# A change to a kernel

A Trainium2 kernel in raw Bass. Each change is traced through the code before it is run; then its result is given, and at the end why.

## The inputs

From the reference program:

~~~python
D_MODEL = 1024
BATCH = 1
SEQ = 512
DEPTH = 2
DEC_BATCH = 8
DEC_SEQ = 4
PAST_LEN = 4096
PAGE_SIZE = 128
N_MIXERS = 2
N_LRU = (DEPTH + 1) // 2
N_GDN = DEPTH // 2
CONV_W = 4
LRU_WIDTH = D_MODEL
LRU_BLOCKS = 4
LRU_BW = LRU_WIDTH // LRU_BLOCKS
LRU_C = 8.0
GDN_HEADS = 8
GDN_DK = 128
GDN_DV = 128
GDN_QK = GDN_HEADS * GDN_DK
GDN_VW = GDN_HEADS * GDN_DV
GDN_CONV_DIM = 2 * GDN_QK + GDN_VW
GDN_IN_DIM = GDN_CONV_DIM + GDN_VW + 2 * GDN_HEADS
GDN_CHUNK = 64
MEM_LEN = 256
XA_HEADS = 4
XA_HD = D_MODEL // XA_HEADS
D_FF = 3 * D_MODEL
N_EXPERTS = 8
TOP_K = 2
D_FF_EXPERT = D_FF // 2
DN_ALPHA = (2 * DEPTH) ** 0.25
DN_BETA = (8 * DEPTH) ** -0.25
LN_EPS = 1e-5
RMS_EPS = 1e-6
kernel_name = "hybrid_rglru_gdn_memxattn_decode_step"
~~~

The reference program's inputs, by name, type and shape:

~~~text
x_prompt: float32 [1, 512, 1024]
x_sample: float32 [8, 4, 1024]
mem_prompt: float32 [1, 256, 1024]
state_lru_h: float32 [1, 8, 1024]
state_lru_conv: float32 [1, 8, 3, 1024]
state_gdn_s: float32 [1, 8, 8, 128, 128]
state_gdn_conv: float32 [1, 8, 3, 3072]
cache_mem_k: float32 [2, 8, 256, 4, 256]
cache_mem_v: float32 [2, 8, 256, 4, 256]
ln_g: float32 [2, 3, 1024]
ln_b: float32 [2, 3, 1024]
xa_wq: float32 [2, 1024, 1024]
xa_wk: float32 [2, 1024, 1024]
xa_wv: float32 [2, 1024, 1024]
xa_wo: float32 [2, 1024, 1024]
lru_w_in: float32 [1, 1024, 2048]
lru_conv_w: float32 [1, 4, 1024]
lru_conv_b: float32 [1, 1024]
lru_gate_w: float32 [1, 4, 256, 512]
lru_gate_b: float32 [1, 4, 512]
lru_lambda: float32 [1, 1024]
lru_w_out: float32 [1, 1024, 1024]
gdn_w_in: float32 [1, 1024, 4112]
gdn_conv_w: float32 [1, 4, 3072]
gdn_a_log: float32 [1, 8]
gdn_dt_bias: float32 [1, 8]
gdn_norm_g: float32 [1, 128]
gdn_w_out: float32 [1, 1024, 1024]
ffn_w_gu: float32 [1, 1024, 6144]
ffn_w_down: float32 [1, 3072, 1024]
moe_router: float32 [1, 1024, 8]
moe_w_gu: float32 [1, 8, 1024, 3072]
moe_w_down: float32 [1, 8, 1536, 1024]
~~~

## The kernel

This version passes the check below. Parts that the changes do not touch are left out, as marked.

~~~python
import concourse.bass as bass
from concourse import mybir
from contextlib import ExitStack
P = 128
D, KT = 1024, 8
TP, NB, TS = 512, 8, 4
NS = NB * TS
T = TP + NS
HT = T // 2
CW, HIST = 4, 3
EXTP = HIST + TP
SEG = HIST + TS
# ... lines 13 to 18 left out
NE, FF, FT = 8, 1536, 12
HALVES = 2
KV1_AT = {0: (0, 4), 1: (4, 8), 2: (8, 12), 3: (12, 16)}
LEVELS = 7
SLEVELS = 2
CAP = 192
CAPS = (208, 192, 168, 160, 144, 136, 128, 128)
# ... lines 26 to 31 stand in the diff
ALPHA = float((2 * NL) ** 0.25)
LRU_C = 8.0
RAW, SPLIT, PIECES = 4, 2, 4
# ... lines 35 to 39 left out
for _r in range(NE):
    _n = 16 * (2 if CAPS[_r] > P else 1)
# ... lines 42 to 59 left out
class Serial:
    def __init__(self, eng, sem):
        self.eng, self.sem, self.base, self.k, self.total = eng, sem, 0, 0, 0
    def __call__(self, ins, sem=None, val=None):
        if sem is None:
# ... lines 65 to 67 left out
            self.eng.wait_ge(self.sem, self.base + self.k)
# ... lines 69 to 71 left out
def repeat(eng, n, body, chain=None, inner=None):
# ... lines 73 to 78 left out
    start, before = chain.base + chain.k, chain.total
    chain.base, chain.k = start, 0
# ... lines 81 to 84 left out
    if n > 1:
        with eng.Fori(1, n) as i:
            chain.base, chain.k = start + i * length, 0
            body(i)
    chain.base, chain.k, chain.total = start + n * length, 0, before + n * length
def ge(eng, sem, val):
    if isinstance(val, int) and val <= 0:
        return
    eng.wait_ge(sem, val)
def trunk(nc, I, O):
    F, R = mybir.dt.float32, mybir.dt.float32r
    ALU, ACT, AX = mybir.AluOpType, mybir.ActivationFunctionType, mybir.AxisListType
    MUL, ADD, SUB = ALU.mult, ALU.add, ALU.subtract
    ds = bass.ds
    with ExitStack() as ctx:
        def sb(name, shape, dt=F):
            return ctx.enter_context(nc.sbuf_tensor(name, shape, dt))
        def sem(name):
# ... lines 103 to 108 stand in the diff
        raw = sb("raw", [P, RAW, KT, P])
        wh = sb("wh", [P, SPLIT, KT, P], R)
        wl = sb("wl", [P, SPLIT, KT, P], R)
        par = sb("par", [P, NPAR])
        tab = sb("tab", [P, NTAB])
        at_h = nc.sbuf_base
        hh = sb("hh", [P, FT, T], R)
# ... lines 116 to 126 stand in the diff
            at = [0]
            def take(*shape):
                n = 1
                for s in shape:
# ... lines 131 to 134 left out
                if len(shape) == 2:
                    v = v.rearrange("p (a b) -> p a b", b=shape[1])
                if len(shape) == 3:
                    v = v.rearrange("p (a b c) -> p a b c", b=shape[1], c=shape[2])
# ... lines 139 to 151 left out
        w_in = [sem(f"w_in{j}") for j in range(RAW)]
        w_split = sem("w_split")
        w_used = sem("w_used")
# ... lines 155 to 161 left out
        lru_ext, lru_conv = sem("lru_ext"), sem("lru_conv")
        lru_gate_full, lru_gate_ev = sem("lru_gate_full"), sem("lru_gate_ev")
        lru_gelu, lru_act, lru_dve, lru_y, lru_yh = (sem("lru_gelu"), sem("lru_act"), sem("lru_dve"),
# ... lines 165 to 181 left out
        r_pe, r_act, r_dve = sem("r_pe"), sem("r_act"), sem("r_dve")
        LOGITS, RANKS, TURNED = 1, 2, 3
        TRIANGLE, EXPONENT = 1, 2
        LOADED, DIFFERENCE, CHOSEN, ORDER, COUNTED, SLOTTED, GATES = 1, 2, 3, 4, 5, 6, 7
        r_row, g_in = sem("r_row"), sem("g_in")
        row_st = sem("row_st")
# ... lines 188 to 193 stand in the diff
                                                      sem("c_rstd"), sem("c_norm"), sem("c_tr"), sem("c_ev"))
        act_chain2, dve_chain2 = sem("act_chain2"), sem("dve_chain2")
        b_pe = sem("b_pe")
# ... lines 197 to 228 left out
        S_O = [S_Q[0] + 8, None]
# ... lines 230 to 237 left out
        S_MOE = S_O[1] + 8
        W_MOE = W_Q1 + 16
# ... lines 240 to 247 left out
        tk = carve(room=WORK - KT * MEM)
# ... lines 249 to 256 left out
        tk = carve()
# ... lines 258 to 270 left out
        own = bass.AP(A_own.tensor, A_own.offset, [A_own.ap[0], [NB * NS, KT], [NS + TS, NB], [1, TS]])
        crossed = ps[:, 3, 0:2 * P].rearrange("p (a h t) -> p h a t", a=2, h=XH)
        high, low = (v[:, :, TP:T].rearrange("p (h a) t -> p h a t", a=2) for v in (xh, xl))
        tk = carve()
# ... lines 275 to 278 left out
        R_over = tk(1).bitcast(mybir.dt.int32)
        R_sel, R_cum, R_sl, R_tmp = tk(NT + 1, 8), tk(NT + 1, 8), tk(NT, 8), tk(NT, 8)
        R_limit, R_base, R_key, R_km, R_kf, R_start, R_ov = tk(8), tk(8), tk(8), tk(8), tk(8), tk(8), tk(8)
        R_ki = tk(8).bitcast(mybir.dt.uint32)
        R_perm, R_pb = tk(NE, 8), tk(NE, 8)
        R_mix, R_gp = tk(NT, NE * 8), tk(NT, NE)
# ... lines 285 to 292 stand in the diff
        tk = carve(moe_x, 2 * KT * T)
        Y_in = [(tk(D), tk(D)) for _ in range(NC)] + [(M_in[0][:, 0, :], M_in[0][:, 1, :])]
        tk = carve()
# ... lines 296 to 307 left out
        tk = carve(flat(x), KT * T)
        G_qkv = [tk(3, T) for _ in range(2)]
        G_z = [tk(T), tk(T), z2]
        tk = carve(moe_h[:, S0:S0 + 4 * T], 4 * T)
        G_kd, G_t, G_vn, G_svn = [tk(NT, P) for _ in range(2)], tk(NC, P), tk(2, P), tk(P)
        tk = carve(moe_h[:, S1:S1 + 4 * T], 4 * T)
# ... lines 314 to 321 left out
        tk = carve()
# ... lines 323 to 325 left out
        def _(sp):
            def load(t, offset, shift, lo=0, hi=RAW):
                for j in range(lo, hi):
# ... lines 329 to 332 left out
                    sp.dma_start(raw[:, j:j + 1, :, :], I["weights"][ds(t * RAW + (j + shift), 1)].rearrange(
                        "o p (k c) -> p o k c", k=KT)).then_inc(w_in[j], 16)
# ... lines 335 to 340 left out
            def cache(l):
                for i in range(RING, PAIRS):
                    sp.wait_ge(c_used, PAIRS * l + i - RING + 1)
                    sp.dma_start(A_ring[i % RING], I["cache"][l, 2 * i:2 * i + 2].rearrange("i p c -> p i c")).then_inc(
                        c_in[i % RING], 16)
            load(0, None, W_KV0)
            sp.wait_ge(w_in[0], 16)
            sp.dma_start(x[:, :, :], I["xT"]).then_inc(ld_x, 16)
            turns(S_KV0[1], RAW, None, None, W_KV0 + 4)
            turns(S_LRU[0], 2 * RAW, None, 8, W_LRU)
            turns(S_KV0[2], RAW, 8, None, W_KV0 + 8)
            turns(S_LRU[2], RAW, None, None, W_LRU + 8)
            turns(S_LRU[3], RAW, 12, None, W_LRU + 12)
            turns(S_KV0[3], RAW, 12, None, W_KV0 + 12)
            turns(S_LOUT, 8, None, 16, W_LOUT)
            turns(S_KV1[0], 4, 16, None, W_KV1)
            for l in range(NL):
                d = (20, 32)[l]
                turns(S_Q[l], 8, None, d, W_Q0 if l == 0 else W_Q1)
                turns(S_O[l], RAW, d, d, (W_Q0 if l == 0 else W_Q1) + 8)
                cache(l)
                turns(S_O[l] + RAW, RAW, d, d, (W_Q0 if l == 0 else W_Q1) + 8 + RAW)
                if l == 0:
                    turns(S_KV1[1], 4, 20, None, W_KV1 + 4)
                    turns(S_FFN, HALVES * 36, None, 24, W_FFN)
                    turns(S_KV1[2], 4, 24, None, W_KV1 + 8)
# ... lines 367 to 380 stand in the diff
            nc.gpsimd.memset(flat(lnsq)[:, 0:D], 0.0).then_inc(zeroed, 1)
            pool.wait_ge(ld_tab, 16)
            one_col = tc("ones", 0, 1).to_broadcast((P, KT * P // PIECES))
            def split(t, first, offset):
                for j in range(RAW):
                    pool.wait_ge(w_in[j], t * 16 + 16)
                    ge(pool, w_used, t * RAW + (j + 1 - SPLIT - (first if j < SPLIT else 0)))
                    h1, l1, r1 = wh[:, j % SPLIT], wl[:, j % SPLIT], raw[:, j]
                    for q in range(PIECES):
                        k0, k1 = q * KT // PIECES, (q + 1) * KT // PIECES
                        nc.gpsimd.tensor_tensor(flat(h1[:, k0:k1]), flat(r1[:, k0:k1]), one_col, MUL).then_inc(pool_hi, 1)
                    for q in range(PIECES):
                        k0, k1 = q * KT // PIECES, (q + 1) * KT // PIECES
                        pool.wait_ge(pool_hi, PIECES * t * RAW + (PIECES * (j - offset) + q + 1))
                        low = nc.gpsimd.tensor_tensor(flat(l1[:, k0:k1]), flat(r1[:, k0:k1]), flat(h1[:, k0:k1]).bitcast(F), SUB)
                    low.then_inc(w_split, 1)
            def turns(slot, n, first, offset):
# ... lines 398 to 409 left out
            pool.wait_ge(r_dve, COUNTED)
            over = pool.value_load(R_over[0:1, 0:1], min_val=0, max_val=1)
            with pool.If(over > 0):
                turns(S_MOE, NE * 36, 0, 32)
            with pool.Else():
                pool.wait_ge(zero_st, 16 * ZEROS)
                pool.wait_ge(r_dve, SLOTTED)
# ... lines 417 to 424 left out
                def fetch(r):
                    c, b = CAPS[r], BASE[r]
                    if r >= 2:
                        pool.wait_ge(m_x, r - 1)
# ... lines 429 to 444 stand in the diff
                    for m in range(2):
                        nc.gpsimd.indirect_dma_start(
                            out=Y_in[tt][m][0:n, :], out_offset=None, in_=rows_y,
                            in_offset=bass.IndirectOffsetOnAxis(ap=R_slot[0:n, m, tt:tt + 1], axis=0)).then_inc(c_in_y[tt], 16)
            pool.end_ifs()
        @nc_block.tensor
        def _(pe):
            mm = nc.tensor.matmul
            def lin_steps(slot, direct, par_, i, ah, al, fresh=None, per=6, signals=(ln_xh, ln_xl)):
                pe.wait_ge(w_split, slot + (1 - direct))
                c = 0
                for n, (w, a) in enumerate(((wh, ah), (wl, ah), (wh, al))):
                    for k in range(KT):
                        if fresh is not None and n != 1:
                            pe.wait_ge(signals[n // 2], fresh + k + 1)
                        for h in range(2):
# ... lines 461 to 463 left out
                            if c == 6 * KT:
                                last.then_inc(w_used, 1)
                            if c % per == 0:
                                yield
            def opening(slot, direct, ah, al, tiles, signals):
                parts = ((wh, ah), (wl, ah), (wh, al))
                for s in range(2):
                    pe.wait_ge(w_split, slot + s + (1 - direct))
# ... lines 472 to 481 left out
                for s in range(2):
# ... lines 483 to 489 left out
                    last.then_inc(w_used, 1)
# ... lines 491 to 493 left out
            def linear(slot, direct, ah, al, freed, base, fresh=None, opened=False):
# ... lines 495 to 502 left out
                for s in range(2 if opened or fresh is not None else 0, 8):
                    if s >= 2:
                        pe.wait_ge(freed, base + s - 1)
# ... lines 506 to 536 left out
            def kv(l, lo, hi):
                if lo == 12 * l:
                    pe.wait_ge(mem_in, 16 if l == 0 else 64)
                for t in range(lo, hi):
                    if l == 0 and 8 <= t < 12 and t % 4 < 2:
                        pe.wait_ge(lru_gelu, 2 + t % 4 + 1)
                    elif l == 0 and t >= 12 and t % 4 < 2:
                        pe.wait_ge(lru_gelu, 6 + t % 4 + 1)
                    elif t >= 2:
                        pe.wait_ge(kv_ev, 16 * l + t - 1)
                    slot = kv_at(l, t)
                    pe.wait_ge(w_in[slot % RAW], 16 * (slot // RAW + 1))
# ... lines 549 to 557 left out
                    last.then_inc(w_used, 1)
# ... lines 559 to 634 left out
            def experts(n, slot, direct, e0, first_ln):
                def one(e):
                    e36, e12, e8 = e * 36 + slot, (e + e0) * FT, (e + e0) * KT
# ... lines 638 to 662 left out
                    pe.wait_ge(f_hl, e12 + (FT - 1))
                    def down(g):
                        for q in range(4 * FT):
# ... lines 666 to 669 left out
                            if q == FT - 1:
                                pe.wait_ge(f_hl, e12 + FT)
# ... lines 672 to 678 left out
                            if k == KT - 1:
                                last.then_inc(w_used, 1)
# ... lines 681 to 695 left out
            def lru_rec(b):
                for j in range(2):
                    if b % 2 == 0:
                        pe.wait_ge(kv_ev, 2 * b + 7 + j)
                    else:
                        pe.wait_ge(lru_gelu, 2 * (b - 1) + j + 1)
                    lin_tile(S_LRU[b] + j, 8 + 4 * (b // 2), j, j, xh, xl, fresh=0 if b == 0 and j == 0 else None,
                             signals=(x_split_h, x_split_l))
            def lru_gel(b):
                for j in range(2):
                    pe.wait_ge(lru_ext, 2 * b + j + 1)
                    lin_tile(S_LRU[b] + 2 + j, 8 + 4 * (b // 2), j, j, xh, xl)
            def lru_gates(b):
                pe.wait_ge(lru_gw_in, 16 * (b + 1))
                pe.wait_ge(lru_conv, 2 * b + 2)
                for g in range(4):
# ... lines 712 to 716 left out
                    last.then_inc(lru_gate_full, 1)
# ... lines 718 to 741 left out
            first = project(0, fresh=KT * 2)
# ... lines 743 to 945 left out
            pe.wait_ge(r_dve, LOADED)
            turn_tokens(EARLY, EARLY + 4)
            pe.wait_ge(r_act, TRIANGLE)
            pe.wait_ge(r_dve, CHOSEN)
# ... lines 950 to 952 left out
            def expert_rows(r):
                c = CAPS[r]
                pe.wait_ge(m_in[r % 2], IN_BY[r])
                if r:
                    pe.wait_ge(m_ye, KT * (r - 1))
                for k in range(KT):
                    o = (k % 2) * CMAX
                    last = nc.tensor.transpose(ps[:, 4 + k // 2, o:o + P], M_in[r % 2][:, 0, k * P:(k + 1) * P], ident)
                    if c > P:
                        last = nc.tensor.transpose(ps[:, 4 + k // 2, o + c - P:o + c], M_in[r % 2][:, 1, k * P:(k + 1) * P], ident)
                last.then_inc(m_x, 1)
            def turn(r, d):
                c = CAPS[r]
                pe.wait_ge(m_yt, KT * r + d + 1)
# ... lines 967 to 994 stand in the diff
                    if k == 0:
# ... lines 996 to 1003 stand in the diff
                        turn(r, d - 1)
            pe.wait_ge(r_dve, COUNTED)
            over = pe.value_load(R_over[0:1, 0:1], min_val=0, max_val=1)
            with pe.If(over > 0):
                pe.wait_ge(r_dve, GATES)
# ... lines 1009 to 1012 left out
                experts(NE, S_MOE, 32, HALVES, 5)
                pe.wait_ge(f_y, KT * (HALVES + NE))
                last_norm(5)
# ... lines 1016 to 1022 stand in the diff
                    pe.wait_ge(c_norm, tt + 1)
                    for hf in range(2):
# ... lines 1025 to 1031 left out
            pe.end_ifs()
        @nc_block.scalar
        def _(act):
            A = nc.scalar.activation
            s = Serial(act, act_chain)
            act.dma_start(A_mem, I["memT"].rearrange("p (a b) -> p a b", b=MEM)).then_inc(mem_in, 16)
            act.wait_ge(mem_in, 16)
            act.dma_start(tab[:, :], I["tables"]).then_inc(ld_tab, 16)
            act.dma_start(par[:, :], I["params"]).then_inc(ld_par, 16)
# ... lines 1041 to 1043 left out
            def kv(l, t):
                act.wait_ge(w_used, kv_at(l, t) + 1)
# ... lines 1046 to 1063 left out
            for i in range(ZEROS):
                n = min(P, ROWS - i * P)
                act.dma_start(rows_x[i * P:i * P + n, :], flat(lnsq)[0:n, 0:D]).then_inc(zero_st, 16)
# ... lines 1067 to 1123 left out
            def piece(l, i):
                act.dma_start(A_ring[i], I["cache"][l, 2 * i:2 * i + 2].rearrange("i p c -> p i c")).then_inc(c_in[i], 16)
            def attention(l):
                for t in range(8):
                    act.wait_ge(w_used, S_Q[l] + t + 1)
# ... lines 1129 to 1157 left out
            def experts(n, slot, e0, gated):
                def one(e):
                    e36, e12 = e * 36 + slot, (e + e0) * FT
                    def up(g):
                        for j in range(2):
                            act.wait_ge(w_used, e36 + g * 4 + (2 * j + 1))
                            ge(act, f_h, e12 + g * 2 + (j - 1))
                            s(A(two(F_s[:, j, :]), pair(2 * j), ACT.Silu), f_silu, e12 + g * 2 + (j + 1))
                            act.wait_ge(f_h, e12 + g * 2 + (j + 1))
# ... lines 1167 to 1172 left out
            def ext(b):
                for j in range(2):
                    act.wait_ge(w_used, S_LRU[b] + j + 1)
# ... lines 1176 to 1181 left out
            def gelu(b):
                for j in range(2):
                    act.wait_ge(w_used, S_LRU[b] + 2 + j + 1)
                    ge(act, lru_y, 2 * (b - 2) + j + 1)
                    s(A(two(L_gel[:, 2 * (b % 2) + j, :]), pair(j), ACT.Gelu_apprx_tanh), lru_gelu, 2 * b + j + 1)
            def sigmoid(b):
                ge(act, lru_dve, 6 * (b - 1) + 6)
                for g in range(4):
                    act.wait_ge(lru_gate_full, 4 * b + g + 1)
# ... lines 1191 to 1195 left out
            def decays(b):
                for j in range(2):
                    act.wait_ge(lru_dve, 6 * b + j + 1)
                    s(A(L_a[:, j, :], L_r[:, j, :], ACT.Exp, scale=-1.0))
                    s(A(L_t[:, j, :], L_r[:, j, :], ACT.Tanh), lru_act, 4 * b + j + 1)
            def root(b, j):
                act.wait_ge(lru_dve, 6 * b + j + 3)
                s(A(L_t[:, j, :], L_t[:, j, :], ACT.Sqrt), lru_act, 4 * b + j + 3)
            def high_part(b, j):
                act.wait_ge(lru_dve, 6 * b + j + 5)
# ... lines 1206 to 1233 left out
            act.dma_start(O["lru_conv"], L_cst).then_inc(out_done, 16)
# ... lines 1235 to 1238 left out
            act.wait_ge(w_used, S_LOUT + 8)
# ... lines 1240 to 1257 left out
            def ext(h, j):
                act.wait_ge(w_used, S_GDN + 4 * h + j + 1)
# ... lines 1260 to 1271 left out
            def gate_z(h):
                act.wait_ge(w_used, S_GDN + 4 * h + 4)
                ge(act, d_on, h - 2)
                s(A(two(G_z[h % 3]), pair(0), ACT.Silu), d_z, h + 1)
            def rows(h):
                ge(act, d_at, h)
                for r, dst in enumerate((G_gc, G_be)):
                    act.dma_start(dst, I["scratch"][r, h:h + 1, :].to_broadcast((P, T))).then_inc(d_row, 16)
            def history(h):
                ge(act, d_conv, 3 * (h - 1) + 1)
                act.dma_start(G_hist, I["gdn_hist"][h].rearrange("p (a b) -> p a b", a=3)).then_inc(d_hist, 16)
# ... lines 1283 to 1302 left out
            def state_in(h):
                ge(act, d_sout, 32 * h)
                act.dma_start(G_s0, I["gdn_s0"][h].rearrange("p (a b) -> p a b", a=NB)).then_inc(d_s0, 16)
# ... lines 1306 to 1326 left out
            for r in range(2):
                act.dma_start(I["scratch"][r], B_r[r][0:GH, :]).then_inc(row_st, 16)
# ... lines 1329 to 1414 left out
            act.dma_start(A_mem, I["memT"].rearrange("p (a b) -> p a b", b=MEM)).then_inc(mem_in, 16)
# ... lines 1416 to 1418 left out
            act.wait_ge(w_used, S_GOUT + 8)
# ... lines 1420 to 1426 left out
            for i in range(2 * NT):
                hf, tt = divmod(i, NT)
                w = P if tt < NC else NS
                act.wait_ge(t_tr, i + 1)
                s(A(T_x[0:w, tt, 512 * hf:512 * hf + 512], ps[0:w, TBANK[i], :], ACT.Copy), t_h, i + 1)
            act.wait_ge(r_dve, DIFFERENCE)
            s(A(R_w[:, :, 0:1], R_w[:, :, 0:1], ACT.Exp), r_act, EXPONENT)
# ... lines 1434 to 1441 stand in the diff
                act.wait_ge(w_used, S_MOE + r * 36 + 24 + ((d + 1) * FT + KT - 1) // KT)
                if d >= 2:
                    act.wait_ge(m_tr, r * KT + d - 1)
                elif r:
                    act.wait_ge(m_tr, (r - 1) * KT + KT - 1 + d)
                s(A(M_yt[:, d % 2, 0:CAPS[r]], ps[:, 2 + d % 2, 0:CAPS[r]], ACT.Copy), m_yt, r * KT + d + 1)
            def expert(r):
# ... lines 1449 to 1460 stand in the diff
                n = P if tt < NC else NS
                for hf in range(2):
# ... lines 1463 to 1469 left out
            with act.If(over > 0):
                for k in range(KT):
                    s(A(xh[:, k, :], x[:, k, :], ACT.Copy), ln_xh, KT * (NLN - 2) + k + 1)
                act.wait_ge(r_row, 2)
                act.dma_start(I["scratch"][0], R_row[0:NE, :]).then_inc(row_st, 16)
                act.wait_ge(row_st, 48)
                def gate_row(e, first):
                    if not first:
                        act.wait_ge(f_h, (e + HALVES) * FT)
                    act.dma_start(F_g, I["scratch"][0, ds(e, 1), :].to_broadcast((P, T))).then_inc(g_in, 16)
                def one(e):
                    gate_row(e, isinstance(e, int))
                    e36, e12 = e * 36 + S_MOE, (e + HALVES) * FT
                    def up(g):
                        for j in range(2):
                            act.wait_ge(w_used, e36 + g * 4 + (2 * j + 1))
                            ge(act, f_h, e12 + g * 2 + (j - 1))
                            s(A(two(F_s[:, j, :]), pair(2 * j), ACT.Silu), f_silu, e12 + g * 2 + (j + 1))
                            act.wait_ge(f_h, e12 + g * 2 + (j + 1))
                            s(A(hh[:, ds(g * 2 + j, 1), :], F_h[:, j:j + 1, :], ACT.Copy), f_hh, e12 + g * 2 + (j + 1))
                    repeat(act, FT // 2, up, s, passed)
                repeat(act, NE, one, s)
# ... lines 1492 to 1500 stand in the diff
                    act.wait_ge(c_stat, tt + 1)
                    s(A(C_rs[0:n, tt, :], C_mv[0:n, tt, 1:2], ACT.Ln, bias=pc("eps5")[0:n, :]))
# ... lines 1503 to 1506 left out
            act.end_ifs()
        @nc_block.vector
        def _(dve):
            V = nc.vector
            s = Serial(dve, dve_chain)
            def split_low(dst, src, hi, sm, val):
                s(V.tensor_tensor(dst, src, hi.bitcast(F), SUB), sm, val)
# ... lines 1514 to 1549 left out
            def add_square(t, n):
                if t:
                    dve.wait_ge(z_pw, KT * n + t + 1)
                    add = V.tensor_tensor(lnsq[:, 1, :], lnsq[:, 1, :], lnr[:, :], ADD)
                    s(add, *((z_acc, (KT - 2) * n + t) if t < KT - 1 else (z_sq, n + 1)))
            def residual(slot, n):
                done = (0, 1, 1, 2, 3)[n]
                for t in range(8):
                    if n == 3:
                        s(V.tensor_tensor(x[:, t, :], xh[:, t, :].bitcast(F), xl[:, t, :].bitcast(F), ADD))
                    dve.wait_ge(w_used, slot + t + 1)
# ... lines 1561 to 1593 left out
            def experts(n, slot, e0, gated, n_ln):
                def one(e):
                    e36, e12, e8 = e * 36 + slot, (e + e0) * FT, (e + e0) * KT
                    if gated:
                        dve.wait_ge(g_in, e * 16 + 16)
                    def up(g):
                        for j in range(2):
                            dve.wait_ge(w_used, e36 + g * 4 + (2 * j + 2))
                            dve.wait_ge(f_silu, e12 + g * 2 + (j + 1))
# ... lines 1603 to 1605 left out
                            dve.wait_ge(f_hh, e12 + g * 2 + (j + 1))
# ... lines 1607 to 1609 left out
                    first = isinstance(e, int) and e == 0
                    for d in range(KT):
                        dve.wait_ge(w_used, e36 + (24 + ((d + 1) * FT + KT - 1) // KT))
# ... lines 1613 to 1660 left out
            def lru_convolve(b):
# ... lines 1662 to 1664 left out
                for j in range(2):
                    k = 2 * b + j
                    dve.wait_ge(lru_ext, 2 * b + j + 1)
# ... lines 1668 to 1674 left out
            def lru(b):
                for j in range(2):
                    dve.wait_ge(lru_gate_ev, 4 * b + j + 1)
                    s(V.tensor_scalar(L_r[:, j, :], L_r[:, j, :], L_sp[:, 0, 2 * b + j:2 * b + j + 1], None, MUL),
                      lru_dve, 6 * b + j + 1)
                for j in range(2):
                    dve.wait_ge(lru_gate_ev, 4 * b + j + 3)
                    s(V.tensor_tensor(L_i[:, j, :], L_i[:, j, :], L_rec[:, b % 2, j, :], MUL))
                for j in range(2):
                    dve.wait_ge(lru_act, 4 * b + j + 1)
                    s(V.tensor_tensor(L_b[:, j, :], L_a[:, j, :], L_a[:, j, :], MUL))
                    s(V.scalar_tensor_tensor(L_t[:, j, :], L_b[:, j, :], 1.0, L_t[:, j, :], ADD, MUL), lru_dve, 6 * b + j + 3)
                for j in range(2):
# ... lines 1688 to 1693 left out
                    dve.wait_ge(lru_act, 4 * b + j + 3)
# ... lines 1695 to 1699 left out
                    dve.wait_ge(lru_gelu, 2 * b + j + 1)
# ... lines 1701 to 1751 left out
            def weights(h):
# ... lines 1753 to 1902 left out
            dve.wait_ge(w_used, S_O[1] + 1)
# ... lines 1904 to 1938 left out
            s(V.tensor_reduce(R_start, R_pb, AX.X, ADD))
            s(V.tensor_tensor(R_sl[:, 0:NC, :], ps[:, 4, 0:NC * 8].rearrange("p (a b) -> p a b", b=8),
                              R_start.unsqueeze(1).to_broadcast((P, NC, 8)), ADD))
            s(V.tensor_tensor(R_sl[0:NS, NC, :], ps[0:NS, 4, NC * 8:NT * 8], R_start[0:NS, :], ADD))
            for m, src in ((0, R_g), (1, R_o)):
                s(V.tensor_tensor(R_tmp, R_sl, src, MUL))
                s(V.tensor_reduce(R_at[:, m, :], R_tmp, AX.X, ADD))
            s(V.tensor_copy(R_slot, R_at), r_dve, SLOTTED)
            dve.wait_ge(r_act, EXPONENT)
            s(V.tensor_scalar(R_w[:, :, 1:2], R_w[:, :, 0:1], 1.0, None, ADD))
            s(V.reciprocal(R_w[:, :, 1:2], R_w[:, :, 1:2]))
            s(V.tensor_tensor(R_w[:, :, 0:1], R_w[:, :, 0:1], R_w[:, :, 1:2], MUL))
            def turned(r, d):
                n = 2 if CAPS[r] > P else 1
                dve.wait_ge(m_tr, r * KT + d + 1)
                if d == 0 and r:
                    dve.wait_ge(m_out, OUT_BY[r - 1])
# ... lines 1956 to 1969 stand in the diff
                    dve.wait_ge(ln_xh, KT * (NLN - 2) + k + 1)
                    split_low(xl[:, k, :], x[:, k, :], xh[:, k, :], ln_xl, KT * (NLN - 2) + k + 1)
                for m, dst in ((0, R_g), (1, R_o)):
                    s(V.tensor_tensor(dst, dst, R_w[:, :, 1 - m:2 - m].to_broadcast((P, NT, NE)), MUL))
                s(V.tensor_tensor(R_g, R_g, R_o, ADD))
# ... lines 1975 to 1978 left out
                s(V.tensor_reduce(R_gp, R_mix.rearrange("p t (r e) -> p t r e", e=NE), AX.X, ADD), r_dve, GATES)
                dve.wait_ge(r_pe, TURNED)
                s(V.tensor_copy(R_row[0:NE, 0:TP], ps[0:NE, 5, :]), r_row, 1)
                s(V.tensor_copy(R_row[0:NE, TP:T], ps[0:NE, 6, 0:NS]), r_row, 2)
                experts(NE, S_MOE, HALVES, True, 5)
# ... lines 1984 to 1992 stand in the diff
                            s(V.tensor_scalar(T_x[0:n, tt, :], T_x[0:n, tt, :], ALPHA, None, MUL))
                turned(NE - 1, KT - 1)
                def statistics(tt):
# ... lines 1996 to 1998 left out
                    for m in range(2):
                        s(V.scalar_tensor_tensor(z, Y_in[tt][m][0:n, :], R_w[0:n, tt, 1 - m:2 - m], z, MUL, ADD))
# ... lines 2001 to 2003 left out
                def normalise(tt):
                    n = P if tt < NC else NS
                    dve.wait_ge(c_rstd, tt + 1)
                    s(V.tensor_scalar(T_x[0:n, tt, :], T_x[0:n, tt, :], C_mv[0:n, tt, 0:1], C_rs[0:n, tt, :], SUB, MUL),
# ... lines 2008 to 2017 left out
def kernel(**inputs):
# ... lines 2019 to 2048 left out
    weights = np.concatenate(order, 0)
# ... lines 2050 to 2100 left out
    I = {k: nc.dram_tensor(k, v.shape, f32, kind="ExternalInput").ap() for k, v in ins.items()}
    O = {k: nc.dram_tensor("out_" + k, v, f32, kind="ExternalOutput").ap() for k, v in outs.items()}
    I["scratch"] = nc.dram_tensor("scratch", (2, GH, T), f32, kind="Internal").ap()
# ... lines 2104 to 2117 left out
~~~

## The check

Each version is built for the chip and then run in the instruction-level simulator with its race detector on. The run must end, and the outputs must be finite and agree with the reference within bounds. A version can fail by a data race, a semaphore race, a deadlock, NaN or inf, wrong values, a read of memory that it has not written, or a refusal by the build. The simulator fills memory that was never written with NaN and refuses most reads of bytes that still belong to an earlier tile.

## Change 1, to the kernel above

~~~diff
--- before.py
+++ after.py
@@ -26,6 +26,8 @@
 CMAX = max(CAPS)
 BASE = tuple(sum(CAPS[:r]) for r in range(8))
 ROWS = sum(CAPS)
+WIDE = 5
+SPLITS = 4
 TBANK = (5, 6, 7, 0, 1, 2, 3, 5, 6, 7)
 EARLY = 3
 BLK = 4
@@ -103,6 +105,7 @@
             return ctx.enter_context(nc.semaphore(name))
         x = sb("x", [P, KT, T])
         at_x = nc.sbuf_base
+        base_x = at_x - 4 * KT * T
         flat = lambda v: v.rearrange("p a b -> p (a b)")
         xh = sb("xh", [P, KT, T], R)
         xl = sb("xl", [P, KT, T], R)
@@ -116,11 +119,14 @@
         hl = sb("hl", [P, FT, T], R)
         WORK = 15200
         work = sb("work", [P, WORK])
+        base_work = nc.sbuf_base - 4 * WORK
         lnsq = sb("lnsq", [P, 2, T])
         lnr = sb("lnr", [P, T])
         ps = ctx.enter_context(nc.psum_tensor("ps", [P, 8, 512], F))
         moe_x = nc.alloc_sbuf_tensor_at("moe_x", [P, 2 * KT * T], F, offset=at_x)
         moe_h = nc.alloc_sbuf_tensor_at("moe_h", [P, 2 * FT * T], F, offset=at_h)
+        moe_wh = nc.alloc_sbuf_tensor_at("moe_wh", [P, SPLITS, KT, P], R, offset=at_x)
+        moe_wl = nc.alloc_sbuf_tensor_at("moe_wl", [P, SPLITS, KT, P], R, offset=at_x + 4 * SPLITS * KT * P)
         rows_x = nc.dram_tensor("rows_x", (ROWS, D), F, kind="Internal").ap()
         rows_y = nc.dram_tensor("rows_y", (ROWS, D), F, kind="Internal").ap()
         def carve(arena=work, room=WORK):
@@ -188,6 +194,14 @@
         zeroed, zero_st = sem("zeroed"), sem("zero_st")
         t_tr, t_h = sem("t_tr"), sem("t_h")
         m_sent, m_in, m_x, m_xe = sem("m_sent"), [sem("m_in0"), sem("m_in1")], sem("m_x"), sem("m_xe")
+        m_wh, WH = lru_gate_full, 4 * BLK
+        m_wl, WL = lru_gate_ev, 4 * BLK
+        m_half, HALF = lru_act, 4 * BLK
+        m_sum, SUM = lru_dve, 6 * BLK
+        m_xl, XL = lru_ext, 2 * BLK
+        m_hf, HF = lru_conv, 2 * BLK
+        m_hp, HP0 = lru_gelu, 2 * BLK
+        PER = FT + KT
         m_silu, m_h, m_yt, m_tr, m_ye, m_out = (sem("m_silu"), sem("m_h"), sem("m_yt"), sem("m_tr"),
                                                 sem("m_ye"), sem("m_out"))
         c_in_y, c_stat, c_rstd, c_norm, c_tr, c_ev = ([sem(f"c_in_y{t}") for t in range(NT)], sem("c_stat"),
@@ -285,8 +299,24 @@
         R_at = tk(2, NT)
         R_slot = tk(2, NT).bitcast(mybir.dt.uint32)
         M_tri = tk(P)
-        M_x, M_h = tk(2, KT, CMAX), tk(FT, CMAX)
         C_st, C_mv, C_rs, C_nb = tk(NT, 12), tk(NT, 2), tk(NT, 1), tk(NT, 1)
+        M_half, M_sum, M_hf = tk(2, CMAX), tk(2, CMAX), tk(2, CMAX)
+        tk(-(M_hf.offset - work[:, :].offset) % 8)
+        M_x1 = tk(2 * KT * CMAX)
+        M_hs = tk(2 * FT * CMAX)
+        moe_x0 = nc.alloc_sbuf_tensor_at("moe_x0", [P, 2 * KT * CMAX], R, offset=base_x)
+        moe_x1 = nc.alloc_sbuf_tensor_at("moe_x1", [P, 2 * KT * CMAX], R, offset=base_work + 4 * (M_x1.offset - work[:, :].offset))
+        moe_hs = nc.alloc_sbuf_tensor_at("moe_hs", [P, 2 * FT * CMAX], R, offset=base_work + 4 * (M_hs.offset - work[:, :].offset))
+        def rows_of(r):
+            c = CAPS[r]
+            if r < WIDE:
+                return (moe_x0, moe_x1)[r % 2][:, 0:2 * KT * c].rearrange("p (k a c) -> p k a c", a=2, c=c)
+            return (flat(x), M_x1)[r % 2][:, 0:KT * c].rearrange("p (k c) -> p k c", c=c)
+        def hidden_of(r):
+            c = CAPS[r]
+            if r < WIDE:
+                return moe_hs[:, 0:2 * FT * c].rearrange("p (f a c) -> p f a c", a=2, c=c)
+            return M_hs[:, 0:FT * c].rearrange("p (f c) -> p f c", c=c)
         tk = carve(moe_h, 2 * FT * T)
         T_x, M_in, M_y = tk(NT, D), [tk(2, D), tk(2, D)], tk(2, D)
         M_s, M_yt = tk(2, CMAX), tk(2, CMAX)
@@ -367,14 +397,29 @@
                     turns(S_GDN, 4 * GH + 8, None, 28, W_GDN)
                     turns(S_KV1[3], 4, 28, None, W_KV1 + 12)
             sp.wait_ge(r_dve, ORDER)
-            for r in range(NE):
-                e = sp.value_load(R_ki[0:1, r:r + 1], min_val=0, max_val=NE - 1)
-                for q in range(36):
-                    slot = S_MOE + 36 * r + q
-                    j = slot % RAW
-                    sp.wait_ge(w_used, slot + 1 - RAW)
-                    sp.dma_start(raw[:, j:j + 1, :, :], I["weights"][ds(e * 36 + (W_MOE + q), 1)].rearrange(
-                        "o p (k c) -> p o k c", k=KT)).then_inc(w_in[j], 16)
+            held = [sp.value_load(R_ki[0:1, r:r + 1], min_val=0, max_val=NE - 1) for r in range(NE)]
+            def expert_slot(n):
+                r, q = divmod(n, 36)
+                j = (S_MOE + n) % RAW
+                sp.dma_start(raw[:, j:j + 1, :, :], I["weights"][ds(held[r] * 36 + (W_MOE + q), 1)].rearrange(
+                    "o p (k c) -> p o k c", k=KT)).then_inc(w_in[j], 16)
+            for n in range(RAW):
+                sp.wait_ge(w_used, S_MOE + n + 1 - RAW)
+                expert_slot(n)
+            sp.wait_ge(r_dve, COUNTED)
+            over = sp.value_load(R_over[0:1, 0:1], min_val=0, max_val=1)
+            with sp.If(over > 0):
+                for n in range(RAW, NE * 36):
+                    sp.wait_ge(w_used, S_MOE + n + 1 - RAW)
+                    expert_slot(n)
+            with sp.Else():
+                for n in range(RAW, NE * 36):
+                    if n - RAW < WIDE * 36:
+                        sp.wait_ge(m_wl, WL + n + 1 - RAW)
+                    else:
+                        sp.wait_ge(w_used, S_MOE + n + 1 - RAW)
+                    expert_slot(n)
+            sp.end_ifs()
             sp.wait_ge(out_done, 16 * N_OUT)
         @nc_block.gpsimd
         def _(pool):
@@ -429,16 +474,31 @@
                     pool.dma_start(M_in[r % 2][:, 0, :], rows_x[b:b + P, :]).then_inc(m_in[r % 2], 16)
                     if c > P:
                         pool.dma_start(M_in[r % 2][:, 1, :], rows_x[b + c - P:b + c, :]).then_inc(m_in[r % 2], 16)
+                def hidden_parts(r, f):
+                    c, n = CAPS[r], r * FT + f
+                    own = hidden_of(r)
+                    pool.wait_ge(m_hf, HF + n + 1)
+                    nc.gpsimd.tensor_copy(own[:, f, 0, :], M_hf[:, f % 2, 0:c]).then_inc(m_hp, 1)
+                    pool.wait_ge(m_hp, HP0 + 2 * n + 1)
+                    nc.gpsimd.tensor_tensor(own[:, f, 1, :], M_hf[:, f % 2, 0:c], own[:, f, 0, :].bitcast(F), SUB).then_inc(m_hp, 1)
                 for r in range(3):
                     fetch(r)
+                for f in range(FT - 1):
+                    hidden_parts(0, f)
                 for r in range(NE):
                     c, b = CAPS[r], BASE[r]
+                    if r + 1 < WIDE:
+                        for f in range(2):
+                            hidden_parts(r + 1, f)
                     pool.wait_ge(m_ye, KT * (r + 1))
                     pool.dma_start(rows_y[b:b + P, :], M_y[:, 0, :]).then_inc(m_out, 16)
                     if c > P:
                         pool.dma_start(rows_y[b + P:b + c, :], M_y[2 * P - c:P, 1, :]).then_inc(m_out, 16)
                     if r + 3 < NE:
                         fetch(r + 3)
+                    if r + 1 < WIDE:
+                        for f in range(2, FT - 1):
+                            hidden_parts(r + 1, f)
                 pool.wait_ge(m_out, OUT_BY[NE - 1])
                 for tt in range(NT):
                     n = P if tt < NC else NS
@@ -967,28 +1027,34 @@
                 if d >= 2:
                     pe.wait_ge(m_ye, KT * r + d - 1)
                 elif d == 0 and r + 1 < NE:
-                    pe.wait_ge(m_xe, KT // 2 * (r + 2))
+                    if r + 1 < WIDE:
+                        pe.wait_ge(m_xl, XL + KT // 2 * (r + 2))
+                    else:
+                        pe.wait_ge(m_xe, KT // 2 * (r + 2))
                 last = nc.tensor.transpose(ps[:, 4 + d % 2, 0:P], M_yt[:, d % 2, 0:P], ident)
                 if c > P:
                     last = nc.tensor.transpose(ps[:, 4 + d % 2, P:2 * P], M_yt[:, d % 2, c - P:c], ident)
                 last.then_inc(m_tr, 1)
             def expert(r):
                 c, e12, e36 = CAPS[r], r * FT, S_MOE + r * 36
+                own, hid = rows_of(r), hidden_of(r)
                 pe.wait_ge(m_xe, KT // 2 * (r + 1))
                 for q in range(24):
                     slot, g, j = e36 + q, q // 4, q % 4
                     if j % 2 == 0:
-                        ge(pe, m_h, e12 + g * 2 + (j // 2 - 1))
+                        ge(pe, m_h, (r - WIDE) * FT + g * 2 + (j // 2 - 1))
+                    if r == WIDE and q in (0, 2):
+                        pe.wait_ge(m_yt, KT * r - 1 + q // 2)
                     pe.wait_ge(w_in[slot % RAW], 16 * (slot // RAW + 1))
                     for k in range(KT):
-                        last = mm(ps[:, j // 2, (j % 2) * c:(j % 2 + 1) * c], raw[:, slot % RAW, k, :], M_x[:, r % 2, k, 0:c],
+                        last = mm(ps[:, j // 2, (j % 2) * c:(j % 2 + 1) * c], raw[:, slot % RAW, k, :], own[:, k, :],
                                   start=(k == 0), stop=(k == KT - 1))
                     last.then_inc(w_used, 1)
                     if q == 3 and r:
                         turn(r - 1, KT - 1)
                 if r + 1 < NE:
                     expert_rows(r + 1)
-                pe.wait_ge(m_h, e12 + FT)
+                pe.wait_ge(m_h, (r - WIDE + 1) * FT)
                 for q in range(KT * FT):
                     d, f = divmod(q, FT)
                     slot, k = e36 + 24 + q // KT, q % KT
@@ -996,8 +1062,47 @@
                         pe.wait_ge(w_in[slot % RAW], 16 * (slot // RAW + 1))
                     if f == 0 and d >= 2:
                         pe.wait_ge(m_yt, r * KT + (d - 1))
-                    last = mm(ps[:, 2 + d % 2, 0:c], raw[:, slot % RAW, k, :], M_h[:, f, 0:c],
+                    last = mm(ps[:, 2 + d % 2, 0:c], raw[:, slot % RAW, k, :], hid[:, f, :],
                               start=(f == 0), stop=(f == FT - 1))
+                    if k == KT - 1:
+                        last.then_inc(w_used, 1)
+                    if f == FT // 2 and d:
+                        turn(r, d - 1)
+            def in_parts(bank, rel, k, moving, first, last_one):
+                c = moving.shape[-1]
+                mm(ps[:, bank, 0:2 * c], moe_wh[:, rel % SPLITS, k, :], moving.rearrange("p a c -> p (a c)"),
+                   start=first, stop=False)
+                return mm(ps[:, bank, 0:c], moe_wl[:, rel % SPLITS, k, :], moving[:, 0, :], start=False, stop=last_one)
+            def wide_expert(r):
+                own, hid, base = rows_of(r), hidden_of(r), r * 36
+                pe.wait_ge(m_xl, XL + KT // 2 * (r + 1))
+                for q in range(24):
+                    f, j = q // 2, q % 2
+                    if j == 0:
+                        if r or f >= 2:
+                            pe.wait_ge(m_sum, SUM + r * FT + f - 1)
+                    if r and q < 2:
+                        pe.wait_ge(m_yt, KT * r - 1 + q)
+                    pe.wait_ge(m_wl, WL + base + q + 1)
+                    for k in range(KT):
+                        last = in_parts(2 * (f % 2) + j, base + q, k, own[:, k], k == 0, k == KT - 1)
+                    last.then_inc(w_used, 1)
+                    if q == 3 and r:
+                        turn(r - 1, KT - 1)
+                if r + 1 < NE:
+                    expert_rows(r + 1)
+                for q in range(KT * FT):
+                    d, f = divmod(q, FT)
+                    rel, k = base + 24 + q // KT, q % KT
+                    if k == 0:
+                        pe.wait_ge(m_wl, WL + rel + 1)
+                    if q == 0:
+                        pe.wait_ge(m_sum, SUM + r * FT + FT - 1)
+                    elif f == 0 and d >= 2:
+                        pe.wait_ge(m_yt, r * KT + (d - 1))
+                    if d == 0:
+                        pe.wait_ge(m_hp, HP0 + 2 * (r * FT + f + 1))
+                    last = in_parts(d % 2, rel, k, hid[:, f], f == 0, f == FT - 1)
                     if k == KT - 1:
                         last.then_inc(w_used, 1)
                     if f == FT // 2 and d:
@@ -1016,7 +1121,7 @@
             with pe.Else():
                 expert_rows(0)
                 for r in range(NE):
-                    expert(r)
+                    (wide_expert if r < WIDE else expert)(r)
                 turn(NE - 1, KT - 1)
                 for tt in range(NT):
                     n = P if tt < NC else NS
@@ -1434,8 +1539,9 @@
             def expert_rows(r):
                 c = CAPS[r]
                 act.wait_ge(m_x, r + 1)
+                own = rows_of(r)
                 for i in range(KT // 2):
-                    s(A(M_x[:, r % 2, 2 * i:2 * i + 2, 0:c],
+                    s(A(own[:, 2 * i:2 * i + 2, 0, :] if r < WIDE else own[:, 2 * i:2 * i + 2, :],
                         ps[:, 4 + i, 0:2 * CMAX].rearrange("p (a b) -> p a b", b=CMAX)[:, :, 0:c], ACT.Copy),
                       m_xe, KT // 2 * r + i + 1)
             def evict(r, d):
@@ -1449,12 +1555,42 @@
                 c, e12, e36 = CAPS[r], r * FT, S_MOE + r * 36
                 for f in range(FT):
                     act.wait_ge(w_used, e36 + 2 * f + 2)
-                    ge(act, m_h, e12 + f - 1)
+                    ge(act, m_h, e12 - WIDE * FT + f - 1)
                     s(A(M_s[:, f % 2, 0:c], ps[:, f % 2, 0:c], ACT.Silu), m_silu, e12 + f + 1)
                 if r + 1 < NE:
                     expert_rows(r + 1)
                 for d in range(KT):
                     evict(r, d)
+            def high_weights(n):
+                if n < WIDE * 36:
+                    slot = S_MOE + n
+                    act.wait_ge(w_in[slot % RAW], 16 * (slot // RAW + 1))
+                    act.wait_ge(w_used, S_MOE if n < SPLITS else slot + 1 - SPLITS)
+                    s(A(moe_wh[:, n % SPLITS], raw[:, slot % RAW], ACT.Copy), m_wh, WH + n + 1)
+            def wide_expert(r):
+                c, e12, base = CAPS[r], r * FT, r * 36
+                own = hidden_of(r)
+                for n in range(24):
+                    high_weights(base + n + SPLITS)
+                    if n % 2 == 0:
+                        continue
+                    f = n // 2
+                    act.wait_ge(w_used, S_MOE + base + n + 1)
+                    s(A(M_half[:, :, 0:c], ps[:, 2 * (f % 2):2 * (f % 2) + 2, c:2 * c], ACT.Copy), m_half, HALF + r * PER + f + 1)
+                    act.wait_ge(m_sum, SUM + e12 + f + 1)
+                    s(A(M_s[:, f % 2, 0:c], M_sum[:, 0, 0:c], ACT.Silu), m_silu, e12 + f + 1)
+                f = FT - 1
+                act.wait_ge(m_hf, HF + e12 + f + 1)
+                s(A(own[:, f, 0, :], M_hf[:, f % 2, 0:c], ACT.Copy), m_hp, HP0 + 2 * (e12 + f) + 1)
+                if r + 1 < NE:
+                    expert_rows(r + 1)
+                d = 0
+                for n in range(24, 36):
+                    high_weights(base + n + SPLITS)
+                    if d < KT and n + 1 == 24 + ((d + 1) * FT + KT - 1) // KT:
+                        act.wait_ge(w_used, S_MOE + base + n + 1)
+                        s(A(M_half[:, 0, 0:c], ps[:, d % 2, c:2 * c], ACT.Copy), m_half, HALF + r * PER + FT + d + 1)
+                        d += 1
             act.wait_ge(r_dve, COUNTED)
             over = act.value_load(R_over[0:1, 0:1], min_val=0, max_val=1)
             def columns(tt):
@@ -1492,9 +1628,11 @@
                 last_norm(5)
             with act.Else():
                 s = Serial(act, act_chain2)
+                for n in range(SPLITS):
+                    high_weights(n)
                 expert_rows(0)
                 for r in range(NE):
-                    expert(r)
+                    (wide_expert if r < WIDE else expert)(r)
                 act.preload_act_table_set("natural_log_exp_and_others")
                 for tt in range(NT):
                     n = P if tt < NC else NS
@@ -1956,14 +2094,63 @@
                 s(V.tensor_copy(M_y[:, 0:n, d * P:(d + 1) * P], ps[:, 4 + d % 2, 0:n * P].rearrange("p (a b) -> p a b", b=P)),
                   m_ye, r * KT + d + 1)
             def expert(r):
-                c, e12 = CAPS[r], r * FT
+                c, e12, own = CAPS[r], r * FT, hidden_of(r)
                 for f in range(FT):
                     dve.wait_ge(m_silu, e12 + f + 1)
-                    s(V.tensor_tensor(M_h[:, f, 0:c], M_s[:, f % 2, 0:c], ps[:, f % 2, c:2 * c], MUL), m_h, e12 + f + 1)
+                    s(V.tensor_tensor(own[:, f, :], M_s[:, f % 2, 0:c], ps[:, f % 2, c:2 * c], MUL), m_h, e12 - WIDE * FT + f + 1)
                     if f == 1 and r:
                         turned(r - 1, KT - 1)
                 for d in range(KT - 1):
                     turned(r, d)
+            def low_weights(n):
+                if n < WIDE * 36:
+                    slot = S_MOE + n
+                    dve.wait_ge(m_wh, WH + n + 1)
+                    s(V.tensor_tensor(moe_wl[:, n % SPLITS], raw[:, slot % RAW], moe_wh[:, n % SPLITS].bitcast(F), SUB), m_wl, WL + n + 1)
+            def low_rows(r):
+                if r < WIDE:
+                    c, own = CAPS[r], rows_of(r)
+                    for i in range(KT // 2):
+                        dve.wait_ge(m_xe, KT // 2 * r + i + 1)
+                        s(V.tensor_tensor(own[:, 2 * i:2 * i + 2, 1, :],
+                                          ps[:, 4 + i, 0:2 * CMAX].rearrange("p (a b) -> p a b", b=CMAX)[:, :, 0:c],
+                                          own[:, 2 * i:2 * i + 2, 0, :].bitcast(F), SUB), m_xl, XL + KT // 2 * r + i + 1)
+            def wide_expert(r):
+                c, e12, base = CAPS[r], r * FT, r * 36
+                own = hidden_of(r)
+                for n in range(24):
+                    low_weights(base + n + SPLITS)
+                    if n % 2 == 0:
+                        continue
+                    f = n // 2
+                    dve.wait_ge(m_half, HALF + r * PER + f + 1)
+                    if f:
+                        dve.wait_ge(m_silu, e12 + f)
+                    s(V.tensor_tensor(M_sum[:, :, 0:c], ps[:, 2 * (f % 2):2 * (f % 2) + 2, 0:c], M_half[:, :, 0:c], ADD), m_sum, SUM + e12 + f + 1)
+                    dve.wait_ge(m_silu, e12 + f + 1)
+                    if f >= 2:
+                        dve.wait_ge(m_hp, HP0 + 2 * (e12 + f - 1))
+                    s(V.tensor_tensor(M_hf[:, f % 2, 0:c], M_s[:, f % 2, 0:c], M_sum[:, 1, 0:c], MUL), m_hf, HF + e12 + f + 1)
+                    if f == 1 and r:
+                        turned(r - 1, KT - 1)
+                f = FT - 1
+                dve.wait_ge(m_hp, HP0 + 2 * (e12 + f) + 1)
+                s(V.tensor_tensor(own[:, f, 1, :], M_hf[:, f % 2, 0:c], own[:, f, 0, :].bitcast(F), SUB), m_hp, HP0 + 2 * (e12 + f + 1))
+                if r + 1 < NE:
+                    low_rows(r + 1)
+                d = 0
+                for n in range(24, 36):
+                    low_weights(base + n + SPLITS)
+                    if d < KT and n + 1 == 24 + ((d + 1) * FT + KT - 1) // KT:
+                        if d:
+                            turned(r, d - 1)
+                        dve.wait_ge(m_half, HALF + r * PER + FT + d + 1)
+                        if d >= 2:
+                            dve.wait_ge(m_tr, r * KT + d - 1)
+                        elif r:
+                            dve.wait_ge(m_tr, (r - 1) * KT + KT - 1 + d)
+                        s(V.tensor_tensor(M_yt[:, d % 2, 0:c], ps[:, d % 2, 0:c], M_half[:, 0, 0:c], ADD), m_yt, r * KT + d + 1)
+                        d += 1
             over = dve.value_load(R_over[0:1, 0:1], min_val=0, max_val=1)
             with dve.If(over > 0):
                 for k in range(KT):
@@ -1984,9 +2171,12 @@
                 last_norm(5)
             with dve.Else():
                 s = Serial(dve, dve_chain2)
+                for n in range(SPLITS):
+                    low_weights(n)
+                low_rows(0)
                 for r in range(NE):
-                    expert(r)
-                    if r == 0:
+                    (wide_expert if r < WIDE else expert)(r)
+                    if r == WIDE:
                         dve.wait_ge(m_sent, 16 * 2 * NT)
                         for tt in range(NT):
                             n = P if tt < NC else NS
~~~

### Trace

1. Hunks in order.
   - Constants WIDE=5 and SPLITS=4.
   - `base_x` and `base_work`, with `moe_wh`/`moe_wl` laid over the xh/xl area.
   - Semaphore aliases with bases: m_wh 16, m_wl 16, m_half 16, m_sum 24, m_xl 8, m_hf 8, m_hp 8.
   - Arena: M_half, M_sum, M_hf, M_x1 and M_hs replace M_x and M_h.
   - SP loads slots 0..3 first, then branches on `over`.
   - Pool gains `hidden_parts` for f 0..10.
   - PE gains `in_parts` and `wide_expert` (banks 0..3 up, 0..1 down).
   - ACT gains `high_weights` and M_half copies, and writes hidden tile 11's high part.
   - DVE gains `low_weights`, `low_rows`, the sums, M_hf, tile 11's low part and M_yt.
   - The T_x scaling moves to r == WIDE.

2. Space. moe_wh and moe_wl take 2*4*8*128 = 8192 floats, inside 2*KT*T = 8704. moe_x0 takes 2*8*208 = 3328, inside x's 4352. The work arena grows by 1248+3328+4992-5824 = 3744 floats plus padding. The rest of that carve is left out, so no total can be formed.

   Are xh and xl dead when moe_wh lands on them? ACT waits for `S_MOE` on w_used and for COUNTED, and its Else branch follows the T_x evictions, which wait for every transpose of x. The printed lines show no later reader in Else. Y_in reuses the area only after `pool.wait_ge(m_out, OUT_BY[NE - 1])`.

3. Matmul shapes. At r=0, c=208: the high-weight matmul writes 0:416 of one bank, under 512, and the low-weight one accumulates on 0:208 with start=False. Each wide bank holds one open group, so no second start clears its written bits. Columns c:2c receive high weight times low rows, and M_half adds them. The product is complete up to low times low.

4. Weight ring. Slot n=4 waits `m_wl, WL + n + 1 - RAW`, that is WL+1, so slot 0's raw bytes have been read by DVE and, through m_wh, by ACT. At the edge n=183, n-4=179 is below 180 and m_wl is used; n=184 uses w_used. `high_weights(4)` waits w_used S_MOE+1, so PE has left split slot 0 before ACT rewrites it, and DVE follows by m_wh. No gap here.

5. Banks in the up phase. PE at f=2 waits SUM+1, the sum of f=0, which itself follows ACT's half copy. At r=1, q=0 and q=1 wait m_yt 7 and 8, which frees banks 0 and 1 from down tiles 6 and 7; f=1 waits SUM+12, which frees banks 2 and 3. Before down, `SUM + r * FT + FT - 1` covers f=10 on banks 0 and 1. Down d=2 waits m_yt r*8+1. The four banks stay ordered.

6. M_half in the down phase: may ACT overwrite half d while DVE still adds it? ACT's copy for d=1 waits w_used at n=26. PE slot 26 covers q=16..23, and q=18 has d=1, f=6, where `turn(r, 0)` waits m_yt r*8+1. So half 1 follows add 0. For d=7, n=35, turn(r,6) at q=90 lies in the same slot. The next expert's first half waits slot 1, whose PE work waits m_yt 8(r+1). The turn's m_yt wait closes it.

7. Progress at the tail. DVE iteration 25 does low_weights(29), needing slot 25 used; that slot contains no turn. It then adds d=0. Iteration 26 needs slot 26, which needs m_yt of d=0, already given. Slot 30 needs turn(r,3): m_yt 4 (iteration 29) and m_ye 2 (iteration 28). Slot 35 needs turn(r,6): m_yt 7 (iteration 34) and m_ye 5 (iteration 32). Pool does f=0,1 of r+1 before waiting on m_ye; DVE reaches turned(r,7) at f=1 without any m_hp wait, since that starts at f>=2. No cycle was found.

8. Expert 4 to 5. turn(4,0) waits m_xe 24. At r=5, PE waits m_yt 39 at q=0 and 40 at q=2. ACT's first m_yt increment waits for later slots, so DVE's 40 increments precede it. The narrow m_h values start at zero through `(r - WIDE) * FT`.

9. m_hp has three incrementers: Pool for f 0..10, ACT for the high part of 11, and DVE for the low part of 11. Take r=0 and omit HP0.
   - Pool's f=10 takes m_hp from 20 to 22, with its own wait `pool.wait_ge(m_hp, HP0 + 2 * n + 1)` at 21.
   - ACT's f=11 does `act.wait_ge(m_hf, HF + e12 + f + 1)`, m_hf 12, then copies and increments m_hp, meant as 23.

   Does m_hf 12 imply m_hp 22? DVE before M_hf for f=11 does `dve.wait_ge(m_hp, HP0 + 2 * (e12 + f - 1))`, which is 20: parts of f=9 only, because M_hf has two buffers. So f=10 on Pool may be pending.

10. Is there another path that orders Pool's f=10 before ACT's f=11? ACT's own waits at n=23 are w_in, w_used slots 23 and 24 of the expert, and m_sum 12. PE's up slots have no m_hp wait; m_sum 12 is DVE's add, which follows only the m_hp wait for f=10 (18). The Serial lines partly left out act after an instruction has been issued; those ahead of this copy likely wait only for ACT's own increments, so they do not order it after Pool's tile 10. No printed line gives the order.

11. Consequence. From 20, the three increments Pool high 10, Pool low 10 and ACT high 11 come in any interleaving. Pool's wait at 21 can be met by ACT's increment while its own copy of tile 10 is unfinished. PE's wait for f=10, `HP0 + 2 * (r * FT + f + 1)` = 22, can be met by high 10 plus high 11, with low 10 still unwritten. DVE's wait at 23 needs all three and holds. The same pattern recurs for r=1..4, where Pool is delayed further by its m_ye wait, stores and fetch. The Trainium skill has engines run independently and ordered only by semaphores, so engine speed is no guarantee.

12. Remaining places, briefly. M_s[f%2] is rewritten by ACT after m_sum f+1, which follows product f-1 on DVE. M_sum is rewritten after m_silu f, and its second half is read earlier in DVE's own order. M_yt waits m_tr as before. GpSimd's new operands are all in SBUF.

13. Weighing. Capacity, banks, weight ring and progress hold in the printed lines. What remains is m_hp's 21 and 22 thresholds, which ACT's unordered increment can satisfy. With usual timing the values may well come out right, but a detector that asks which increment can meet a wait should object at expert 0, tile 10 against 11. A data race on tile 10's low part is a consequence of the same fault and ranks second. The forecast is a semaphore race.

Verdict before the run: it fails with a semaphore race (chance of passing: 19 in 100).

### Result

The version failed with a semaphore race.

~~~text
SemaphoreRace: Activation (I-24651) increments semaphore 121:lru_gelu from 30 to 31 and is not ordered after Pool (I-6374)'s wait for it >= 29, which can be met by Pool (I-6372) (incremented it to 29) and also by this update: on hardware the wait may pass after either.
~~~

## Trying a fix

Steps 9 to 11 found this fault. With HP0 = 8, Pool's wait for 29 is tile 10's threshold of 21, Pool's increment to 29 is its high part, and Activation's 30 to 31 is tile 11's high part on `lru_gelu`. Activation must first wait for both parts of tile 10.

~~~diff
--- before.py
+++ after.py
@@ -1582,4 +1582,5 @@
                 f = FT - 1
                 act.wait_ge(m_hf, HF + e12 + f + 1)
+                act.wait_ge(m_hp, HP0 + 2 * (e12 + f))
                 s(A(own[:, f, 0, :], M_hf[:, f % 2, 0:c], ACT.Copy), m_hp, HP0 + 2 * (e12 + f) + 1)
                 if r + 1 < NE:
~~~

The new wait is for 30 at expert 0, so Activation's 31 follows every counted part of tile 10. It recurs for experts 1 to 4 through `e12`. Pool's tile 10 needs only m_hf 11, given before m_hf 12, so no cycle arises. The wait adds no space or increment. The next expert's Pool increments follow tile 11 through the vector engine. A second fault in the later phases could have been hidden, which is the main risk. Chance of passing: 77 in 100.

The patched version passed the check.

The run confirms that the added wait leaves no fault for the check to find; the patched version was not run on a chip. It cures the fault. ACT's last high copy, and the work after it on ACT, can no longer overlap Pool's tile 10. The forecast's "needs only m_hf 11" is false: Pool also waits for its own m_hp threshold, and in experts 1 to 4 tile 10 follows the `m_ye` wait, stores and fetch.

## Why change 1 failed

The rule comes from the message, with a point settled for waits of at least a count. An increment that the wait did not count, and by which the wait can also be met, must be ordered after the wait or after the increments that the wait counted. ACT's increment was ordered after neither.

Before the change the hidden tiles had one counter, `m_h`, which the vector engine alone incremented, so its own order protected each threshold.

A chip could be harmed: PE could pass its wait for tile 10 while `own[:, 10, 1, :]` is unwritten. The code settles this; not run.

The trace in hindsight. Steps 9 and 10 decided it: ACT's increment lacked order.

Step 10, "w_used slots 23 and 24 of the expert": false. At n=23 `high_weights(base + 27)` waits `slot + 1 - SPLITS`, that is S_MOE + base + 24, and the eviction's wait is also S_MOE + base + 24; both mean slot 23 done.

Step 11, "come in any interleaving": false. Pool's low 10 needs 21 first, so it cannot be the first of the three.

The result settles the doubt over Serial's left-out lines: they gave no order. The data race ranked second in step 13 is absent from the patched version, since the new wait puts ACT after low 10. Step 2 could form no space total, so step 13's "Capacity" said more than the printed lines show; the version was built and run.

To carry over. When a change lets several engines increment one counting semaphore, check for each wait near a hand-over that the next engine's increment, which the wait does not count, is ordered after that wait or after the increments that the wait counts; a double-buffer wait that trails by a tile does not give that order.
